# A change to a kernel

A Trainium2 kernel in Tile. Each change is traced through the code before it is run; then its result is given, and at the end why.

## The inputs

From the reference program:

~~~python
D_MODEL = 1024
BATCH = 1
SEQ = 256
DEPTH = 1
PLE_DIM = 256
N_DIFF_HEADS = 8
DIFF_HEAD_DIM = 64
DIFF_V_DIM = 2 * DIFF_HEAD_DIM
N_RET_HEADS = 4
RET_KEY_DIM = 128
RET_VAL_DIM = 2 * RET_KEY_DIM
D_FF = 4 * D_MODEL
Q_BLOCK = 128
RET_CHUNK = 128
EPS = 1e-6
DIFF_QK_W = N_DIFF_HEADS * 2 * DIFF_HEAD_DIM
DIFF_V_W = N_DIFF_HEADS * DIFF_V_DIM
RET_QK_W = N_RET_HEADS * RET_KEY_DIM
RET_V_W = N_RET_HEADS * RET_VAL_DIM
IN_SPLITS = (DIFF_QK_W, DIFF_QK_W, DIFF_V_W,
             RET_QK_W, RET_QK_W, RET_V_W, RET_V_W,
             D_MODEL, D_MODEL)
D_IN = sum(IN_SPLITS)
N_MIXERS = 2
MLSTM_HEADS = 4
MLSTM_DQK = D_MODEL // (2 * MLSTM_HEADS)
MLSTM_DV = D_MODEL // MLSTM_HEADS
MLSTM_QK = MLSTM_HEADS * MLSTM_DQK
MLSTM_V = MLSTM_HEADS * MLSTM_DV
MLSTM_IN = 2 * MLSTM_QK + 2 * MLSTM_V + 2 * MLSTM_HEADS
CHUNK = 64
SCONV_WIDTH = D_MODEL
CONV_K = 3
D_FF_2 = 2816
_drawn_inputs = setup_inputs
def setup_inputs(seed=0):
    out = dict(first_inputs(seed))
    for name, value in second_inputs(seed + 1).items():
        if name != "x":
            out[name + "_2"] = value
    return out
def setup_inputs(seed=0):
    import zlib
    import numpy as np
    out = dict(_drawn_inputs(seed))
    spreads = {}
    factors = {'lam_k1': 3.012,
     'lam_q2': 3.145,
     'g_diff_sub': 4.529,
     'g_ple': 29.309,
     'l0_mlstm_head_norm_2': 5.396,
     'l0_norm_ffn_2': 4.13,
     'l0_ffn_conv_b_2': 4.197,
     'final_norm_2': 8.725,
     'g_ret_sub': 6.646}
    for name, (base, spread) in spreads.items():
        noise = np.random.default_rng([zlib.crc32(name.encode()), seed]).standard_normal(out[name].shape)
        drawn = base * np.exp(spread * noise) if base else spread * noise
        out[name] = __import__('jax').numpy.asarray(drawn.astype(out[name].dtype))
    for name, factor in factors.items():
        out[name] = (out[name] * factor).astype(out[name].dtype)
    return out
~~~

## The kernel

This version passes the check below. Parts that the changes do not touch are left out, as marked.

~~~python
import math
from contextlib import ExitStack
import numpy as np
import concourse.bass as bass
import concourse.tile as tile
from concourse import mybir
from concourse._compat import with_exitstack
F32 = mybir.dt.float32
F32R = mybir.dt.float32r
ACTF = mybir.ActivationFunctionType
ALU = mybir.AluOpType
AXX = mybir.AxisListType.X
P = 128
T = 256
D = 1024
EPS = 1e-6
LAM_INIT = 0.8 - 0.6 * math.exp(-0.3 * 0)
LNEXP = "natural_log_exp_and_others"
NBUF = 6
NRAW = 4
NWARM = 9
NRAWUP = 2
JOINT = (("q0", "k0"), ("wo0", "wo1"), ("f1_0", "f1_1"), ("pg0", "pg1"), ("mq0", "mk0"), ("mw0", "mw1"), ("ug0", "uv0"))
NUP = 2816 // 256
NPAR = 65 + 176 + 2
PAD = 32
GAINS = [
# ... lines 28 to 30 left out
def _plan():
    slabs = []
    index = {}
    def slab(name, w, k0, nk, cl):
        index[name] = len(slabs)
        slabs.append((name, w, k0, nk, cl))
    for j in (0,):
        slab("q0", "w_in", 0, 8, 0)
        slab("k0", "w_in", 0, 8, 1024)
    for j in range(4):
# ... lines 41 to 82 left out
def _rows(slab):
    name, w, k0, nk, cl = slab
    return ((0, 1), (2, 3, 4), (5, 6, 7)) if name == "mv0" else (tuple(range(nk // 2)), tuple(range(nk // 2, nk)))
def _width(slab):
    return 264 if slab[0] == "mv0" else 2048 // slab[3]
def _place(name):
    n = name[0:2]
    if n == "dn" or name in ("va0", "va1", "vr2", "vr3", "gr1", "mv1", "mv2"):
        return 1, 1
    if n in ("va", "vr", "gr", "mv", "mo"):
        return 3, 3
    if n == "wp":
        return 0, 2
    return 3, 1
def _steps(ks, m):
    ks = list(ks)
    cuts = {(4, 0): (2, 2), (4, 1): (1, 3), (2, 0): (2,), (2, 1): (2,), (3, 0): (1, 2), (3, 1): (3,)}[len(ks), m]
    steps = []
    for n in cuts:
        steps += [(q, k) for q in range(3) for k in ks[:n]]
        ks = ks[n:]
    return steps
@with_exitstack
def block_kernel(ctx: ExitStack, tc: tile.TileContext, I, out):
    nc = tc.nc
    V, S, TE = nc.vector, nc.scalar, nc.tensor
    const = ctx.enter_context(tc.tile_pool(name="const", bufs=1))
    wpool = ctx.enter_context(tc.tile_pool(name="w", bufs=3))
    big = ctx.enter_context(tc.tile_pool(name="big", bufs=11))
    work = ctx.enter_context(tc.tile_pool(name="work", bufs=2))
    psum = ctx.enter_context(tc.tile_pool(name="psum", bufs=4, space=bass.MemoryType.PSUM))
    def bigt(name, dt=F32, cols=2048, place=0):
        return big.tile([P, 2112], dt, tag="big", name=name)[:, 16 * place:16 * place + cols]
    def c8(t):
        return t.rearrange("p (c t) -> p c t", t=T)
    def mmbank(name):
        return psum.tile([P, 512], F32, tag="mm", name=name)
    def aux(name):
        return psum.tile([P, 512], F32, tag="aux", name=name)
    def wk(name, cols, tag=None, bufs=2, parts=P):
        return work.tile([parts, cols], F32, tag=tag or name, name=name, bufs=bufs)
    def b2(ap):
        return ap.unsqueeze(1).to_broadcast([P, 2, T])
    def pr(ap):
        return ap.rearrange("p (c t) -> p c t", c=2)
    slabs, index, order = _plan()
    NS = len(slabs)
# ... lines 130 to 134 left out
    def geometry(i):
        return len(_rows(slabs[i])[0]), _width(slabs[i])
    def dma_to(n):
        while state["dma"] < min(n, len(order)):
            i, s = order[state["dma"]]
            name = slabs[i][0]
            kk, cw = len(_rows(slabs[i])[s]), _width(slabs[i])
            raw = wpool.tile([P, 1024], F32, tag="raw", name=f"raw_{name}_{s}", bufs=NRAW)
            v = raw[:, 0:kk * cw].rearrange("p (k n) -> p k n", k=kk)
            nc.sync.dma_start(out=raw[:, 0:kk * cw], in_=I["w"][state["dma"], :, 0:kk * cw])
            raw_t[i, s] = v
            state["dma"] += 1
    def slot_of(tag, i, s):
        name = slabs[i][0]
        kk, cw = len(_rows(slabs[i])[s]), _width(slabs[i])
        pitch = -(-cw // 64) * 64
        sh = 16 * _place(name)[tag == "lo"]
        t = wpool.tile([P, 1088], F32R, tag=tag, name=f"{tag}_{name}_{s}", bufs=NBUF)
        return t[:, sh:sh + kk * pitch].rearrange("p (k n) -> p k n", k=kk)[:, :, 0:cw]
    def high_to(n):
        while state["high"] < min(n, len(order)):
            i, s = order[state["high"]]
            dma_to(state["high"] + 1)
            hi_t[i, s] = slot_of("hi", i, s)
            S.activation(hi_t[i, s], raw_t[i, s], ACTF.Copy)
            state["high"] += 1
    def split_to(n):
        while state["split"] < min(n, len(order)):
            i, s = order[state["split"]]
            high_to(state["split"] + 1)
            raw = raw_t.pop((i, s))
            lo_t[i, s] = slot_of("lo", i, s)
            V.tensor_tensor(out=lo_t[i, s], in0=raw, in1=hi_t[i, s].bitcast(F32), op=ALU.subtract)
            state["split"] += 1
            dma_to(state["split"] + NRAW)
    def advance(gen):
        try:
            next(gen)
            return True
        except StopIteration:
            return False
    def slot():
        high_to(state["done"] + NBUF)
        pending[:] = [(i, g) for i, g in pending if advance(g)]
        split_to(state["done"] + NBUF)
        while state["done"] < len(order) and order[state["done"]] in used:
            state["done"] += 1
    STAT = 10 ** 6
    def drain(upto=None):
        while True:
            now = [(i, g) for i, g in pending if upto is None or i <= upto]
            if not now:
                return
            for e in now:
                if not advance(e[1]):
                    pending.remove(e)
    def later(i, f):
        def gen():
            r = f()
            if r is not None:
                yield from r
        pending.append((i, gen()))
    def need(i, s):
        split_to(order.index((i, s)) + 1)
    def pe_b(ps, i, xh, xl, ks, m, start, stop):
        kk = geometry(i)[0]
        o = ps[:, m * T:(m + 1) * T]
        sl = slice(m * P, (m + 1) * P)
        steps = _steps(ks, m)
        for n, (q, k) in enumerate(steps):
            wv = (lo_t if q == 2 else hi_t)[i, k // kk]
            TE.matmul(o, lhsT=wv[:, k % kk, sl], rhs=(xl if q == 1 else xh)[:, k, :], start=start and n == 0,
                      stop=stop and n == len(steps) - 1, skip_group_check=True)
    def pe_a(ps, i, xh, xl, ks, t, start, stop):
        o = ps[:, t * T:(t + 1) * T]
        ts = slice(t * P, (t + 1) * P)
        steps = _steps(ks, t)
        for n, (q, k) in enumerate(steps):
            wv = (lo_t if q == 2 else hi_t)[i, k // 4]
            TE.matmul(o, lhsT=(xl if q == 1 else xh)[:, k, ts], rhs=wv[:, k % 4, :], start=start and n == 0,
                      stop=stop and n == len(steps) - 1, skip_group_check=True)
    hooks_pe, hooks_post, hooks_mid = {}, {}, {}
    def at(name, pe=None, post=None, off=0, mid=False):
        i = index[name] + off
        if mid:
            hooks_mid.setdefault(i, []).append((pe, post))
            return
        if pe:
            hooks_pe.setdefault(i, []).append(pe)
        if post:
            hooks_post.setdefault(i, []).append(post)
    def after(i, *posts):
        if i in hooks_pe:
            drain(i - 1)
            for f in hooks_pe.pop(i):
                f()
        slot()
        for f in list(posts) + hooks_post.pop(i, []):
            later(i, f)
# ... lines 234 to 247 left out
    def step_b(name, xh, xl, post):
        i = index[name]
        ps = mmbank(f"ps_{name}")
        def piece(s):
            for m in range(2):
                pe_b(ps, i, xh, xl, range(4 * s, 4 * s + 4), m, s == 0 and m == 0, s == 1 and m == 1)
        halves(i, piece)
        after(i, lambda: post(ps))
    def step_a(name, xh, xl, post):
        i = index[name]
        ps = mmbank(f"ps_{name}")
        def piece(s):
            for t in range(2):
                pe_a(ps, i, xh, xl, range(4 * s, 4 * s + 4), t, s == 0 and t == 0, s == 1 and t == 1)
        halves(i, piece)
        after(i, lambda: post(ps))
    def step_wide(name, xh, xl):
        i = index[name]
        cw = _width(slabs[i])
        pss = [mmbank(f"ps_{name}_0"), aux(f"ps_{name}_1")]
        def piece(s):
            for t in range(2):
                ts = slice(t * P, (t + 1) * P)
                ks = _rows(slabs[i])[s]
                for q, k in _steps(ks, t):
                    TE.matmul(pss[t][:, 0:cw], lhsT=(xl if q == 1 else xh)[:, k, ts],
                              rhs=(lo_t if q == 2 else hi_t)[i, s][:, k - ks[0], :], start=k == 0 and q == 0,
                              stop=k == 7 and q == 2, skip_group_check=True)
        halves(i, piece)
        after(i)
        return pss
    def joint(names, xh, xl, stat_pe, stat_post, posts, early=None, wait=1):
        idx = [index[n] for n in names]
        pss = [mmbank(f"ps_{n}") for n in names]
        def stat():
            drain()
            stat_pe()
            stat_post()
        def tail():
            if early is None:
                stat()
            for i, ps, post in zip(idx, pss, posts):
                later(i, lambda ps=ps, post=post: post(ps))
            for i in idx:
                for f in hooks_post.pop(i, []):
                    later(i, f)
# ... lines 294 to 297 left out
                    pe_b(ps, i, xh, xl, ks, m, ks[0] == 0 and m == 0, ks[0] == 6 and m == 1)
                if ks[0] != 4:
                    used.add((i, ks[0] // 4))
                if i == idx[1] and ks[0] == early:
                    stat()
                if ks[0] != 6 or i == idx[0]:
                    slot()
        for i in idx:
            if i in hooks_pe:
                for f in hooks_pe.pop(i):
                    f()
        if wait:
            slot()
            tails.append((idx[1] + wait, tail))
        else:
            slot()
            tail()
    with tc.manual_schedule():
        S.preload_act_table_set(LNEXP)
        x = bigt("x0")
        xT = c8(x)
        par = const.tile([P, NPAR + PAD], F32, name="par")[:, 0:NPAR]
        nc.scalar.dma_start(out=par[:, 0:8], in_=I["par"][:, 0:8])
        first = [wpool.tile([P, 1024], F32, tag="raw", name=f"raw_{n}", bufs=NRAW) for n in range(4)]
        for c in range(4):
            nc.sync.dma_start(out=x[:, c * 512:(c + 1) * 512], in_=I["x_cols"][:, c * 512:(c + 1) * 512])
            for n in (c // 2 * 2, c // 2 * 2 + 1):
                cs = slice(c % 2 * 512, c % 2 * 512 + 512)
                nc.sync.dma_start(out=first[n][:, cs], in_=I["w"][n, :, cs])
        nc.sync.dma_start(out=par[:, 8:NPAR], in_=I["par"][:, 8:NPAR])
        state["dma"] = 4
        dma_to(5)
        ones = const.tile([P, P], F32, name="ones")
        V.memset(ones, 1.0 / D)
        epst = const.tile([P, 1], F32, name="epst")
        V.memset(epst, EPS)
        warm = aux("warm")
        for _ in range(NWARM):
            TE.matmul(warm[:, 0:P], lhsT=ones, rhs=ones, start=True, stop=True)
        ident = const.tile([P, P], F32, name="ident")
        nc.gpsimd.dma_start(out=ident, in_=I["c_ident"])
        lamt = wk("lamt", 768, tag="lg")[:, 0:T].rearrange("p (j d) -> p j d", j=4)
        cD = bigt("cD")
        maskT = const.tile([P, 384], F32, name="maskT")
        def newton(v, y0, w, name, out_t=None, parts=P, eps=EPS):
            t = wk(f"nt_{name}", w, tag=f"nt{w}", parts=parts, bufs=1)
            V.tensor_tensor(out=t, in0=y0, in1=y0, op=ALU.mult)
            V.scalar_tensor_tensor(out=t, in0=v, scalar=eps, in1=t, op0=ALU.add, op1=ALU.mult)
            V.tensor_scalar(out=t, in0=t, scalar1=-0.5, scalar2=1.5, op0=ALU.mult, op1=ALU.add)
            r = out_t if out_t is not None else wk(f"nr_{name}", w, tag=f"nr{w}", parts=parts, bufs=1 if w == T else 2)
            V.tensor_tensor(out=r, in0=t, in1=y0, op=ALU.mult)
            return r
        def rs_act(v, w, name, parts=P):
            y0 = wk(f"y0_{name}", w, tag=f"y0{w}", parts=parts)
            S.activation(y0, v, ACTF.Ln, bias=epst[0:parts, :])
            S.activation(y0, y0, ACTF.Exp, scale=-0.5)
            return y0
        hh, hl = bigt("hh", F32R), bigt("hl", F32R)
        hhv, hlv = c8(hh), c8(hl)
        goff = _offsets()
        def gcol(n, c=0):
            return par[:, goff[n] + c:goff[n] + c + 1]
        sqt = {}
        def sq_new(key):
            sqt[key] = wk(f"sqa_{key}", 512, tag="sqb" if key == "n5" else "sqa", bufs=1)
        def sq_add(key, src, j, scale=None):
            dst = sqt[key] if j == 0 else wk(f"sq_{key}_{j}", 512, tag="sq512", bufs=2)
            if scale is None:
                S.activation(dst, src, ACTF.Square)
            else:
                for c in range(2):
                    S.activation(dst[:, c * T:(c + 1) * T], src[:, c, :], ACTF.Square, scale=scale(2 * j + c))
            if j:
                V.tensor_tensor(out=sqt[key], in0=sqt[key], in1=dst, op=ALU.add)
            if j == 3:
                s = wk(f"sqs_{key}", T, tag="ssb" if key == "n5" else "ssa", bufs=1)
                V.tensor_tensor(out=s, in0=sqt[key][:, 0:T], in1=sqt[key][:, T:512], op=ALU.add)
                sqt[key] = s
        def split_gain(src, hv, lv, j, g, cs=(0, 1)):
            for c in cs:
                S.activation(hv[:, 2 * j + c, :], src[:, c, :], ACTF.Copy, scale=g(2 * j + c))
            for c in cs:
                V.scalar_tensor_tensor(out=lv[:, 2 * j + c, :], in0=src[:, c, :], scalar=g(2 * j + c),
                                       in1=hv[:, 2 * j + c, :].bitcast(F32), op0=ALU.mult, op1=ALU.subtract)
        def split_plain(src, hv, lv):
            S.activation(hv, src, ACTF.Copy)
            yield
            V.tensor_tensor(out=lv, in0=src, in1=hv.bitcast(F32), op=ALU.subtract)
        r1 = wk("r1", T, bufs=1)
        r1q = wk("r1q", T, bufs=1)
        r1c = wk("r1c", 2, bufs=1)
        lam = wk("lam", 1, bufs=1)
        def x_split(j, cs=(0, 1)):
            split_gain(xT[:, 2 * j:2 * j + 2, :], hhv, hlv, j, lambda c: gcol("g_mix", c), cs)
        sq_new("n1")
        for n in range(4):
            for tag, d in (("hi", hi_t), ("lo", lo_t)):
                d[order[n]] = slot_of(tag, *order[n])
        def first_split(n, ks):
            rv, hv, lv = first[n].rearrange("p (k n) -> p k n", k=4)[:, ks, :], hi_t[order[n]][:, ks, :], lo_t[order[n]][:, ks, :]
            S.activation(hv, rv, ACTF.Copy)
            V.tensor_tensor(out=lv, in0=rv, in1=hv.bitcast(F32), op=ALU.subtract)
        for k in range(2):
            x_split(0, (k,))
            first_split(0, slice(k, k + 1))
        first_split(1, slice(0, 2))
        for c in range(1, 4):
            x_split(c)
            sq_add("n1", x[:, (c - 1) * 512:c * 512], c - 1)
            for n in (c // 2 * 2, c // 2 * 2 + 1):
                first_split(n, slice(c % 2 * 2, c % 2 * 2 + 2))
        sq_add("n1", x[:, 1536:2048], 3)
        state["high"] = state["split"] = 4
        split_to(6)
        store = {}
        def r1_pe():
            pv = aux("pv_n1")
            TE.matmul(pv[:, 0:T], lhsT=ones, rhs=sqt["n1"], start=True, stop=True)
            store["pv1"] = pv
        def r1_post():
            pv = store.pop("pv1")
            y0 = rs_act(pv[:, 0:T], T, "n1")
            newton(pv[:, 0:T], y0, T, "n1", r1)
            V.tensor_scalar(out=r1q, in0=r1, scalar1=0.125, scalar2=None, op0=ALU.mult)
        def col_pe(key, r):
            def f():
                pc = aux(f"pc_{key}")
                for t in range(2):
                    TE.transpose(pc[:, t * P:(t + 1) * P], r[:, t * P:(t + 1) * P], ident)
                store[key] = pc
            return f
        def col_post(key, rc):
            def f():
                pc = store.pop(key)
                V.tensor_copy(rc, pc[:, 0:T].rearrange("p (t n) -> p t n", n=P)[:, :, 0])
            return f
        qt, kt = {}, {}
        def post_q(j):
            def f(ps):
                qt[j] = wk(f"qt{j}", 512, tag="qt", bufs=2)
                V.tensor_tensor(out=pr(qt[j]), in0=pr(ps), in1=b2(r1q), op=ALU.mult)
            return f
        def post_k(j):
            def f(ps):
                kt[j] = wk(f"kt{j}", 512, tag="kt", bufs=3)
                V.tensor_tensor(out=pr(kt[j]), in0=pr(ps), in1=b2(r1), op=ALU.mult)
            return f
        def post_tok(dst, j, rc):
            def f(ps):
                for t in range(2):
                    S.activation(dst[:, t, j * T:(j + 1) * T], ps[:, t * T:(t + 1) * T], ACTF.Copy, scale=rc[:, t:t + 1])
            return f
        def post_tok_split(dh, dl, j, rc, o):
            def f(ps):
                for t in range(2):
                    S.activation(dh[:, t, o:o + T], ps[:, t * T:(t + 1) * T], ACTF.Copy, scale=rc[:, t:t + 1])
                yield
                for t in range(2):
                    V.scalar_tensor_tensor(out=dl[:, t, o:o + T], in0=ps[:, t * T:(t + 1) * T], scalar=rc[:, t:t + 1],
                                           in1=dh[:, t, o:o + T].bitcast(F32), op0=ALU.mult, op1=ALU.subtract)
            return f
        def weighed(ps, w, name):
            s_ = wk(f"w_{name}", 384, tag="a")
            V.tensor_tensor(out=s_, in0=ps[:, 0:384], in1=w, op=ALU.mult)
            sp = work.tile([P, 768], F32R, tag="lg", name=f"ws_{name}", bufs=2)
            sh, sl = sp[:, 0:384], sp[:, 384:768]
            S.activation(sh, s_, ACTF.Copy)
            V.tensor_tensor(out=sl, in0=s_, in1=sh.bitcast(F32), op=ALU.subtract)
            return sh, sl
        def mix(o, sp, blocks):
            for q, (c, vh, vl) in enumerate(blocks):
                h_, l_ = sp[0][:, c:c + P], sp[1][:, c:c + P]
                TE.matmul(o, lhsT=h_, rhs=vh, start=q == 0, stop=False)
                TE.matmul(o, lhsT=l_, rhs=vh, start=False, stop=False)
                TE.matmul(o, lhsT=h_, rhs=vl, start=False, stop=q == len(blocks) - 1)
        def post_scaled(dst, j, r):
            def f(ps):
                V.tensor_tensor(out=dst[:, 2 * j:2 * j + 2, :], in0=pr(ps), in1=b2(r), op=ALU.mult)
            return f
        def lam_calc():
            pl = wk("pl", T, tag="nt256", bufs=1)[:, 0:64]
            sl_ = wk("sl", 2, bufs=1)
            for j in range(2):
                V.tensor_tensor(out=pl, in0=lamt[:, 2 * j, :], in1=lamt[:, 2 * j + 1, :], op=ALU.mult)
                V.tensor_reduce(out=sl_[:, j:j + 1], in_=pl, op=ALU.add, axis=AXX)
            S.activation(sl_, sl_, ACTF.Exp)
            V.tensor_tensor(out=lam, in0=sl_[:, 0:1], in1=sl_[:, 1:2], op=ALU.subtract)
            V.tensor_scalar(out=lam, in0=lam, scalar1=LAM_INIT, scalar2=None, op0=ALU.add)
            gd = wk("gd", 1, bufs=1)
            V.tensor_scalar(out=gd, in0=gcol("g_diff_sub"), scalar1=1.0 - LAM_INIT, scalar2=None, op0=ALU.mult)
            store["gd"] = gd
        va = bigt("va").rearrange("p (t n) -> p t n", t=2)
        yah, yal = bigt("yah", F32R), bigt("yal", F32R)
        yahv, yalv = c8(yah), c8(yal)
        def attention(h, base):
            st = {}
            slope = 2.0 ** (-8.0 * (h + 1) / 8)
            def s0_pe():
                q, k = qt[h // 2], kt[h // 2]
                c0 = (h % 2) * T
                st["sc"] = [aux(f"sc{h}_{c}") for c in range(2)]
                for o, n, qo in ((0, T, P), (T, P, 0)):
                    for c in range(2):
                        r = slice(64 * c, 64 * c + 64)
                        TE.matmul(st["sc"][c][:, o:o + n], lhsT=q[r, c0 + qo:c0 + qo + P], rhs=k[r, c0:c0 + n],
                                  start=True, stop=True)
            def s0_post():
                lg = wk(f"lg{h}", 768, tag="lg", bufs=2).rearrange("p (c n) -> p c n", c=2)
                for c in range(2):
                    V.scalar_tensor_tensor(out=lg[:, c, :], in0=cD[:, 0:384], scalar=slope, in1=st["sc"][c][:, 0:384],
                                           op0=ALU.mult, op1=ALU.add)
                nm = wk(f"nm{h}", 4, tag="nm")
                V.tensor_reduce(out=nm[:, 0:2], in_=lg[:, :, 0:T], op=ALU.max, axis=AXX, negate=True)
                V.tensor_reduce(out=nm[:, 2:4], in_=lg[:, :, T:384], op=ALU.max, axis=AXX, negate=True)
                del st["sc"]
                yield
                sm = wk(f"sm{h}", 4, tag="sm")
                for b, sl in ((0, slice(0, T)), (2, slice(T, 384))):
                    for c in range(2):
                        S.activation(lg[:, c, sl], lg[:, c, sl], ACTF.Exp, bias=nm[:, b + c:b + c + 1],
                                     accum_out=sm[:, b + c:b + c + 1])
                st["lg"], st["sm"] = lg, sm
            def s0b_post():
                lg, sm = st.pop("lg"), st.pop("sm")
                V.reciprocal(out=sm, in_=sm)
                V.tensor_scalar(out=sm[:, 1:4:2], in0=sm[:, 1:4:2], scalar1=lam, scalar2=None, op0=ALU.mult)
                a = wk(f"a{h}", 384, tag="a")
                for b, sl in ((0, slice(0, T)), (2, slice(T, 384))):
                    V.tensor_scalar(out=lg[:, 1, sl], in0=lg[:, 1, sl], scalar1=sm[:, b + 1:b + 2], scalar2=None, op0=ALU.mult)
                    V.scalar_tensor_tensor(out=a[:, sl], in0=lg[:, 0, sl], scalar=sm[:, b:b + 1], in1=lg[:, 1, sl],
                                           op0=ALU.mult, op1=ALU.subtract)
                st["a"] = a
            def s1_pe():
                a = st.pop("a")
                pa = aux(f"pa{h}")
                TE.transpose(pa[:, 0:P], a[:, T:384], ident)
                TE.transpose(pa[:, P:T], a[:, 0:P], ident)
                TE.transpose(pa[:, T:384], a[:, P:T], ident)
                st["pa"] = pa
            def s1_post():
                at_ = wk(f"aT{h}", 384, tag="aT")
                S.copy(at_, st.pop("pa")[:, 0:384])
                st["aT"] = at_
            def s2_pe():
                at_ = st.pop("aT")
                py = aux(f"py{h}")
                hs = slice(h * P, (h + 1) * P)
                TE.matmul(py[:, 0:P], lhsT=at_[:, 0:P], rhs=va[:, 0, hs], start=True, stop=True)
                TE.matmul(py[:, P:T], lhsT=at_[:, P:T], rhs=va[:, 0, hs], start=True, stop=False)
                TE.matmul(py[:, P:T], lhsT=at_[:, T:384], rhs=va[:, 1, hs], start=False, stop=True)
                st["py"] = py
            def s2_post():
                py = st.pop("py")
                y = wk(f"ya{h}", T, tag="ya")
                S.copy(y, py[:, 0:T])
                ss = wk(f"ass{h}", 2, tag="ss2")
                jk = wk(f"ysq{h}", T, tag="ysq")
                for t in range(2):
                    ts = slice(t * P, (t + 1) * P)
                    S.activation(jk[:, ts], py[:, ts], ACTF.Square, scale=P ** -0.5, accum_out=ss[:, t:t + 1])
                y0 = rs_act(ss, 2, f"a{h}")
                yield
                rs = newton(ss, y0, 2, f"a{h}")
                for t in range(2):
                    ts = slice(t * P, (t + 1) * P)
                    V.tensor_scalar(out=y[:, ts], in0=y[:, ts], scalar1=rs[:, t:t + 1], scalar2=None, op0=ALU.mult)
                st["y"] = y
            def s3_pe():
                y = st.pop("y")
                pt = aux(f"pyt{h}")
                for t in range(2):
                    ts = slice(t * P, (t + 1) * P)
                    TE.transpose(pt[:, ts], y[:, ts], ident)
                st["pt"] = pt
            def s3_post():
                pt = st.pop("pt")
                S.activation(yahv[:, h, :], pt[:, 0:T], ACTF.Copy, scale=store["gd"])
                yield
                V.scalar_tensor_tensor(out=yalv[:, h, :], in0=pt[:, 0:T], scalar=store["gd"],
                                       in1=yahv[:, h, :].bitcast(F32), op0=ALU.mult, op1=ALU.subtract)
            at("q0", s0_pe, s0_post, base)
            at("q0", None, s0b_post, base + 1)
            at("q0", s1_pe, s1_post, base + 2)
            at("q0", s2_pe, s2_post, base + 3)
            at("q0", s3_pe, s3_post, base + 5)
        for h, base in enumerate((3, 5, 8, 10, 12, 14, 16, 17)):
            attention(h, base)
        def retention(h, base):
            st = {}
            def r0_pe():
                ps = aux(f"rs{h}")
                TE.matmul(ps[:, 0:T], lhsT=krt[:, h, 0:P], rhs=qrt[:, h, :], start=True, stop=True)
                TE.matmul(ps[:, T:384], lhsT=krt[:, h, P:T], rhs=qrt[:, h, P:T], start=True, stop=True)
                st["ps"] = ps
            def r0_post():
                st["s"] = weighed(st.pop("ps"), cD[:, 384 * (h + 1):384 * (h + 2)], f"r{h}")
            def r1_pe_():
                s_ = st.pop("s")
                py = aux(f"ry{h}")
                hs = slice(h * T, (h + 1) * T)
                mix(py[:, 0:T], s_, [(0, vrh[:, 0, hs], vrl[:, 0, hs])])
                mix(py[:, T:512], s_, [(P, vrh[:, 0, hs], vrl[:, 0, hs]), (T, vrh[:, 1, hs], vrl[:, 1, hs])])
                st["py"] = py
            def r1_post_():
                py = pr(st.pop("py"))
                ss = wk(f"rss{h}", 2, tag="ss2")
                jk = wk(f"rsq{h}", T, tag="ysq")
                S.copy(yn[:, :, h * T:(h + 1) * T], py)
                for t in range(2):
                    S.activation(jk, py[:, t, :], ACTF.Square, scale=T ** -0.5, accum_out=ss[:, t:t + 1])
                y0 = rs_act(ss, 2, f"r{h}")
                yield
                newton(ss, y0, 2, f"r{h}", rsr[:, 2 * h:2 * h + 2])
            at("q0", r0_pe, r0_post, base)
            at("q0", r1_pe_, r1_post_, base + 1)
        for h, base in enumerate((18, 20, 21, 22)):
            retention(h, base)
        at("va1", None, lam_calc)
        i, ps0 = index["q0"], [mmbank(f"ps_{n}") for n in ("q0", "k0")]
        for c in range(4):
            for j in range(2):
                for m in range(2):
                    pe_b(ps0[j], i + j, hhv, hlv, range(2 * c, 2 * c + 2), m, c == 0 and m == 0, c == 3 and m == 1)
                if c % 2:
                    used.add((i + j, c // 2))
                    slot()
        def r1_tail():
            drain()
            r1_pe()
            r1_post()
            for j, post in enumerate((post_q(0), post_k(0))):
                later(i, lambda j=j, post=post: post(ps0[j]))
        tails.append((i + 2, r1_tail))
        nc.sync.dma_start(out=cD[:, 0:384], in_=I["c_mask"][:, 0:384])
        nc.gpsimd.dma_start(out=lamt, in_=I["lam"].rearrange("p (j d) -> p j d", j=4))
        step_a("va0", hhv, hlv, lambda ps: store.update(va0=ps))
        def r1c_tail():
            col_pe("c1", r1)()
            later(i, col_post("c1", r1c))
            later(i, lambda: post_tok(va, 0, r1c)(store.pop("va0")))
        tails.append((i + 3, r1c_tail))
        for j in range(1, 4):
            step_a(f"va{j}", hhv, hlv, post_tok(va, j, r1c))
        nc.sync.dma_start(out=cD[:, 384:1920], in_=I["c_mask"][:, 384:1920])
        nc.sync.dma_start(out=maskT, in_=I["c_mask"][:, 1920:2304])
        for j in range(1, 4):
            step_b(f"q{j}", hhv, hlv, post_q(j))
            step_b(f"k{j}", hhv, hlv, post_k(j))
        qk = bigt("qkr")
        qrt, krt = c8(qk)[:, 0:4, :], c8(qk)[:, 4:8, :]
        for j in range(2):
            step_b(f"qr{j}", hhv, hlv, post_scaled(qrt, j, r1))
        for j in range(2):
            step_b(f"kr{j}", hhv, hlv, post_scaled(krt, j, r1))
        vrh, vrl = (bigt(n, F32R).rearrange("p (t n) -> p t n", t=2) for n in ("vrh", "vrl"))
        yn = bigt("yn").rearrange("p (t n) -> p t n", t=2)
        rsr = wk("rsr", 8, bufs=1)
        for j in range(4):
            step_a(f"vr{j}", hhv, hlv, post_tok_split(vrh, vrl, j, r1c, j * T))
        gr, ga = bigt("gr").rearrange("p (t n) -> p t n", t=2), c8(bigt("ga"))
        def silu_gr():
            for t in range(2):
                S.activation(gr[:, t, :], gr[:, t, :], ACTF.Silu)
        def gate_tok(y, j, c, gate):
            hs = slice(j * T, (j + 1) * T)
            for t in range(2):
                V.scalar_tensor_tensor(out=y[:, t, hs], in0=y[:, t, hs], scalar=c[:, 2 * j + t:2 * j + t + 1],
                                       in1=gate[:, t, hs], op0=ALU.mult, op1=ALU.mult)
        def turn_pe(y, j, key):
            pt = aux(f"tu_{key}{j}")
            for d in range(2):
                for t in range(2):
                    TE.transpose(pt[:, d * T + t * P:d * T + (t + 1) * P], y[:, t, j * T + d * P:j * T + (d + 1) * P], ident)
            store[f"tu_{key}{j}"] = pr(pt)
        def turn_post(hv, lv, j, key, g):
            split_gain(store.pop(f"tu_{key}{j}"), hv, lv, j, lambda c: gcol(g, c))
        def yr_alloc():
            store["yrh"], store["yrl"] = c8(bigt("yrh", F32R)), c8(bigt("yrl", F32R))
        def sig(dst, js):
            def f():
                for j in js:
                    S.activation(dst[:, 2 * j:2 * j + 2, :], dst[:, 2 * j:2 * j + 2, :], ACTF.Sigmoid)
            return f
        at("ga2", None, silu_gr)
        at("ga3", None, yr_alloc)
        for j, n in enumerate(("ga2", "ga3", "gb0", "gb1")):
            at(n, None, lambda j=j: gate_tok(yn, j, rsr, gr))
        for j, n in enumerate(("ga3", "gb0", "gb1", "gb2")):
            at(n, lambda j=j: turn_pe(yn, j, "r"),
               lambda j=j: turn_post(store["yrh"], store["yrl"], j, "r", "g_ret_sub"))
        at("gb1", None, sig(ga, range(4)))
        for j in range(4):
            step_a(f"gr{j}", hhv, hlv, post_tok(gr, j, r1c))
        for j in range(4):
            step_b(f"ga{j}", hhv, hlv, post_scaled(ga, j, r1))
        gb = c8(bigt("gb"))
        at("gb2", None, sig(gb, range(3)))
        at("gb3", None, sig(gb, range(3, 4)))
        at("gb3", None, lambda: S.preload_act_table_set(LNEXP) and None)
        for j in range(4):
            step_b(f"gb{j}", hhv, hlv, post_scaled(gb, j, r1))
        yrhv, yrlv = store["yrh"], store["yrl"]
        mh, ml = bigt("mh", F32R), bigt("ml", F32R)
        mhv, mlv = c8(mh), c8(ml)
        mx = {}
        def post_wd(j):
            def f(ps):
                mx[j] = wk(f"mx{j}", 768, tag="lg")[:, 0:512]
                V.tensor_tensor(out=pr(mx[j]), in0=pr(ps), in1=ga[:, 2 * j:2 * j + 2, :], op=ALU.mult)
            return f
        def post_wr(j):
            def f(ps):
                t = gb[:, 2 * j:2 * j + 2, :]
                V.tensor_tensor(out=t, in0=pr(ps), in1=t, op=ALU.mult)
                m = pr(mx.pop(j))
                V.tensor_tensor(out=m, in0=m, in1=t, op=ALU.add)
                yield
                yield from split_plain(m, mhv[:, 2 * j:2 * j + 2, :], mlv[:, 2 * j:2 * j + 2, :])
            return f
        drain()
        for j in range(4):
            step_b(f"wd{j}", yahv, yalv, post_wd(j))
            step_b(f"wr{j}", yrhv, yrlv, post_wr(j))
        h2h, h2l = c8(bigt("h2h", F32R)), c8(bigt("h2l", F32R))
        def nop():
            return None
        def post_res(key, j, hv, lv, g, r=None):
            def f(ps):
                xp = xT[:, 2 * j:2 * j + 2, :]
                if r is None:
                    V.tensor_tensor(out=xp, in0=pr(ps), in1=xp, op=ALU.add)
                else:
                    t = wk(f"pr_{key}{j}", 768, tag="lg")[:, 0:512]
                    V.tensor_tensor(out=pr(t), in0=pr(ps), in1=b2(r), op=ALU.mult)
                    V.tensor_tensor(out=xp, in0=xp, in1=pr(t), op=ALU.add)
                yield
                split_gain(xp, hv, lv, j, lambda c: gcol(g, c))
                later(STAT, lambda: sq_add(key, xp, j))
            return f
        sq_new("n2")
        drain(STAT - 1)
        joint(["wo0", "wo1"], mhv, mlv, nop, nop, [post_res("n2", j, h2h, h2l, "g_mlp") for j in (0, 1)])
        for j in (2, 3):
            step_b(f"wo{j}", mhv, mlv, post_res("n2", j, h2h, h2l, "g_mlp"))
        r2 = wk("r2", T, tag="r1", bufs=1)
        def r2_pe_():
            pv = aux("pv_n2")
            TE.matmul(pv[:, 0:T], lhsT=ones, rhs=sqt["n2"], start=True, stop=True)
            store["pv2"] = pv
        def r2_post_():
            pv = store.pop("pv2")
            y0 = wk("y0_n2", T, tag="y0256")
            S.activation(y0, pv[:, 0:T], ACTF.Ln, bias=epst)
            S.activation(y0, y0, ACTF.Exp, scale=-1.0)
            V.scalar_tensor_tensor(out=r2, in0=pv[:, 0:T], scalar=EPS, in1=y0, op0=ALU.add, op1=ALU.mult)
            V.tensor_scalar(out=r2, in0=r2, scalar1=-1.0, scalar2=2.0, op0=ALU.mult, op1=ALU.add)
            V.tensor_tensor(out=r2, in0=r2, in1=y0, op=ALU.mult)
        ah, al = {}, {}
        def post_f1(j):
            def f(ps):
                if j % 4 == 0:
                    ah[j // 4], al[j // 4] = c8(bigt(f"ah{j}", F32R)), c8(bigt(f"al{j}", F32R))
                r = wk(f"rl{j}", 512, tag="sq512", bufs=2)
                a = wk(f"ra{j}", 768, tag="lg")[:, 0:512]
                S.activation(r, ps, ACTF.Relu)
                yield
                V.scalar_tensor_tensor(out=a, in0=ps, scalar=0.0, in1=r, op0=ALU.max, op1=ALU.mult)
                yield
                jj = j % 4
                yield from split_plain(pr(a), ah[j // 4][:, 2 * jj:2 * jj + 2, :], al[j // 4][:, 2 * jj:2 * jj + 2, :])
            return f
        drain(STAT - 1)
        joint(["f1_0", "f1_1"], h2h, h2l, r2_pe_, r2_post_, [post_f1(0), post_f1(1)])
        for j in range(2, 16):
            step_b(f"f1_{j}", h2h, h2l, post_f1(j))
        pn = wk("pn", 512, tag="qt")
        nc.sync.dma_start(out=pn, in_=I["p_cols"])
        pTh, pTl = (pr(work.tile([P, 512], F32R, tag="kt", name=n, bufs=3)) for n in ("pTh", "pTl"))
        at("f2_0_1", None, lambda: split_plain(pr(pn), pTh, pTl))
        h3h, h3l = c8(bigt("h3h", F32R)), c8(bigt("h3l", F32R))
        sq_new("n3")
        drain()
        for j in range(4):
            ps = mmbank(f"ps_f2_{j}")
            for kg in range(4):
                i = index[f"f2_{j}_{kg}"]
                def piece(s):
                    for m in range(2):
                        pe_b(ps, i, ah[kg], al[kg], range(4 * s, 4 * s + 4), m, kg == 0 and s == 0 and m == 0,
                             kg == 3 and s == 1 and m == 1)
                halves(i, piece)
                after(i, *([lambda j=j, ps=ps: post_res("n3", j, h3h, h3l, "g_ple", r2)(ps)] if kg == 3 else []))
        pw = c8(bigt("pw"))
        r3 = wk("r3", T, tag="r1q", bufs=1)
        i = index["wp"]
        need(i, 0)
        need(i, 1)
        for j in range(4):
            ps = mmbank(f"ps_wp{j}")
            for m in range(2):
                o = ps[:, m * T:(m + 1) * T]
                sl = slice((2 * j + m) * P, (2 * j + m + 1) * P)
                for k in range(2):
                    hv, lv = hi_t[i, k], lo_t[i, k]
                    TE.matmul(o, lhsT=hv[:, 0, sl], rhs=pTh[:, k, :], start=k == 0, stop=False)
                    TE.matmul(o, lhsT=hv[:, 0, sl], rhs=pTl[:, k, :], start=False, stop=False)
                    TE.matmul(o, lhsT=lv[:, 0, sl], rhs=pTh[:, k, :], start=False, stop=k == 1)
            later(i, lambda j=j, ps=ps: S.copy(pw[:, 2 * j:2 * j + 2, :], pr(ps)) and None)
            if j == 1:
                slot()
        used |= {(i, 0), (i, 1)}
        drain()
        slot()
        def r3_pe():
            pv = aux("pv_n3")
            TE.matmul(pv[:, 0:T], lhsT=ones, rhs=sqt["n3"], start=True, stop=True)
            store["pv3"] = pv
        def r3_post():
            pv = store.pop("pv3")
            y0 = rs_act(pv[:, 0:T], T, "n3")
            newton(pv[:, 0:T], y0, T, "n3", r3)
# ... lines 819 to 840 left out
        def squares(xp, j):
            for _ in range((2, 2, 1, 0)[j]):
                yield
            while store.get("squared", 0) < j:
                yield
            store["squared"] = j + 1
            sq_add("n4", xp, j)
            sq_add("n5", xp, j, scale=lambda c: gcol("g_final", c))
# ... lines 849 to 856 left out
        def r4_pe():
            pv = aux("pv_n4")
            TE.matmul(pv[:, 0:T], lhsT=ones, rhs=sqt["n4"], start=True, stop=True)
            TE.matmul(pv[:, T:512], lhsT=ones, rhs=sqt["n5"], start=True, stop=True)
            store["pv4"] = pv
# ... lines 862 to 874 left out
        def r4_late():
            m4 = store.pop("m4")
            y0 = rs_act(m4, T, "n4")
            yield
            newton(m4, y0, T, "n4", r4)
# ... lines 880 to 883 left out
        def gates0(pss):
            for t in range(2):
                for q in range(2):
                    S.activation(gtokv[:, t, 32 * q:32 * q + 4], pss[t][:, T + 4 * q:T + 4 * q + 4], ACTF.Copy, scale=rrc[:, t:t + 1])
        def gates1_pe():
            pg = aux("pg_t")
            for t in range(2):
                TE.transpose(pg[0:64, t * P:(t + 1) * P], gtokv[:, t, :], ident)
            gt["pg"] = pg
# ... lines 893 to 904 left out
        def gates2():
# ... lines 906 to 917 left out
            mp = work.tile([P, 512], F32R, tag="qt", name="mp", bufs=2)[0:4, :]
# ... lines 919 to 921 left out
        def gates3_pe():
            pa = aux("pa_g")
            for t in range(2):
                for q, src in enumerate((gt["a"], gt["me"][:, T:512])):
                    TE.transpose(pa[:, 8 * q + 4 * t:8 * q + 4 * t + 4], src[:, t * P:(t + 1) * P], ident[0:4, 0:4])
            gt["pa"] = pa
        def gates3_post():
            ac = wk("acol", 16, bufs=1)
            V.tensor_copy(ac, gt.pop("pa")[:, 0:16])
            gt["ac"] = ac
        dm = bigt("dm").rearrange("p (h n) -> p h n", h=4)
        pick = const.tile([P, 512], F32R, name="pick")[0:4, :]
        S.activation(pick.rearrange("p (h n) -> p h n", h=4), ident[0:4, 0:4].unsqueeze(2).to_broadcast([4, 4, P]), ACTF.Copy)
        def decay_pe(j):
            pm = aux(f"mm{j}")
            for c in range(2):
                h = 2 * j + c
                sel = pick[:, h * P:(h + 1) * P]
                TE.matmul(pm[:, c * T:(c + 1) * T], lhsT=sel, rhs=gt["mp"][:, 0:T], start=True, stop=False)
                TE.matmul(pm[:, c * T:(c + 1) * T], lhsT=sel, rhs=gt["mp"][:, T:512], start=False, stop=True)
            gt[f"pm{j}"] = pm
        def decay_post(j):
            pm, ac = gt.pop(f"pm{j}"), gt["ac"]
            for c in range(2):
                h = 2 * j + c
                for o, n, q, a in ((0, T, 0, ac[:, h:h + 1]), (T, P, P, ac[:, 4 + h:5 + h])):
                    V.scalar_tensor_tensor(out=dm[:, h, o:o + n], in0=pm[:, c * T + q:c * T + q + n], scalar=a,
                                           in1=maskT[:, o:o + n], op0=ALU.subtract, op1=ALU.max)
            yield
            d = dm[:, 2 * j:2 * j + 2, 0:384]
            S.activation(d, d, ACTF.Exp, scale=-1.0)
# ... lines 953 to 961 left out
        def mlstm(h, n0, n1):
            st = {}
            va_, dc = ((0, T), (2, 0))[h % 2]
            def h0_pe():
                ps = aux(f"ms{h}")
                TE.matmul(ps[:, 0:T], lhsT=mkt[:, h, 0:P], rhs=mqt[:, h, :], start=True, stop=True)
                TE.matmul(ps[:, T:384], lhsT=mkt[:, h, P:T], rhs=mqt[:, h, P:T], start=True, stop=True)
                st["ps"] = ps
            def h0_post():
                if h < 2:
                    yield
                st["d"] = weighed(st.pop("ps"), dm[:, h, 0:384], f"m{h}")
            def h1_pe():
                d = st.pop("d")
                vs = slice(514 * (h // 2) + T * (h % 2), 514 * (h // 2) + T * (h % 2) + 258)
                py = [(mmbank if h == 1 else aux)(f"my{h}_{t}") for t in range(2)]
                mix(py[0][:, 0:258], d, [(0, mvh[:, 0, vs], mvl[:, 0, vs])])
                mix(py[1][:, 0:258], d, [(P, mvh[:, 0, vs], mvl[:, 0, vs]), (T, mvh[:, 1, vs], mvl[:, 1, vs])])
                st["py"] = py
            def h1_post():
# ... lines 982 to 998 left out
                yield
                rs = newton(v, y0, 2, f"m{h}")
                V.tensor_tensor(out=mc[:, 2 * h:2 * h + 2], in0=q, in1=rs, op=ALU.mult)
            at(n0, h0_pe, h0_post)
            at(n1, h1_pe, h1_post)
        def xnorm():
            for c in range(8):
                V.scalar_tensor_tensor(out=xT[:, c, :], in0=xT[:, c, :], scalar=gcol("g_final", c), in1=r4,
                                       op0=ALU.mult, op1=ALU.mult)
        def mv0_tail(pss):
            col_pe("c5", rr)()
            i = index["mq1"]
            later(i, col_post("c5", rrc))
            later(i, lambda: gates0(pss))
            later(i, lambda: post_halves(mvh, mvl, rrc, [pss[t][:, 0:T] for t in range(2)]))
        def post_halves(dh, dl, rc, pts):
            for t in range(2):
                S.activation(dh[:, t, 0:T], pts[t], ACTF.Copy, scale=rc[:, t:t + 1])
            yield
            for t in range(2):
                V.scalar_tensor_tensor(out=dl[:, t, 0:T], in0=pts[t], scalar=rc[:, t:t + 1], in1=dh[:, t, 0:T].bitcast(F32),
                                       op0=ALU.mult, op1=ALU.subtract)
# ... lines 1021 to 1023 left out
        at("mo0", None, r4_late)
        for j, n in enumerate(("mv2", "mv2")):
            at(n, lambda j=j: decay_pe(j), lambda j=j: decay_post(j))
        mlstm(2, "mv3", "mo0")
# ... lines 1028 to 1041 left out
        def post_mo(j):
            def f(ps):
                for t in range(2):
                    S.activation(og[:, t, j * T:(j + 1) * T], ps[:, t * T:(t + 1) * T], ACTF.Copy if j < 2 else ACTF.Sigmoid,
                                 scale=rrc[:, t:t + 1])
                if j == 3:
                    S.preload_act_table_set(LNEXP)
            return f
        def og01():
            for t in range(2):
                S.activation(og[:, t, 0:512], og[:, t, 0:512], ACTF.Sigmoid)
# ... lines 1053 to 1067 left out
        def r6_pe():
            pv = aux("pv_n6")
            TE.matmul(pv[:, 0:T], lhsT=ones, rhs=sqt["n6"], start=True, stop=True)
            store["pv6"] = pv
        cvt = par[:, goff["conv"]:goff["conv"] + 176]
        def r6_post():
            pv = store.pop("pv6")
            y0 = rs_act(pv[:, 0:T], T, "n6")
            newton(pv[:, 0:T], y0, T, "n6", r6)
            for j in range(4):
                later(0, lambda j=j: h7_split(j))
        gh, gl = {}, {}
        h7h, h7l = c8(bigt("h7h", F32R)), c8(bigt("h7l", F32R))
        def h7_split(j):
            for _ in range(j):
                yield
            s2 = slice(2 * j, 2 * j + 2)
            t = pr(wk(f"h7_{j}", 768, tag="lg")[:, 0:512])
            for c in range(2):
                V.scalar_tensor_tensor(out=t[:, c, :], in0=xT[:, 2 * j + c, :], scalar=gcol("l0_norm_ffn_2", 2 * j + c), in1=r6,
                                       op0=ALU.mult, op1=ALU.mult)
            yield
            yield from split_plain(t, h7h[:, s2, :], h7l[:, s2, :])
# ... lines 1091 to 1110 left out
        def post_ug(j):
            def f(ps):
                yield from conv(ps, 2 * j, 2 * j, f"g{j}")
                y = ug[j] = pr(ring[:, (2 * j) % 4, :])
                S.activation(y, y, ACTF.Silu)
                if j == NUP - 1:
                    S.preload_act_table_set(LNEXP)
            return f
        def post_uv(j):
            def f(ps):
                yield from conv(ps, 22 + 2 * j, 2 * j + 1, f"v{j}")
                y = pr(ring[:, (2 * j + 1) % 4, :])
                V.tensor_tensor(out=y, in0=ug.pop(j), in1=y, op=ALU.mult)
                yield
                b, r = divmod(2 * j, 8)
                if r == 0:
                    gh[b], gl[b] = c8(bigt(f"gh{b}", F32R)), c8(bigt(f"gl{b}", F32R, place=2))
                yield from split_plain(y, gh[b][:, r:r + 2, :], gl[b][:, r:r + 2, :])
            return f
        xtok = bigt("xtok").rearrange("p (t d) -> p t d", t=2)
        def xtok_pe(t, n):
            def f():
                pt = aux(f"xt{t}{n}")
                for c in range(4):
                    TE.transpose(pt[:, c * P:(c + 1) * P], xT[:, 4 * n + c, t * P:(t + 1) * P], ident)
                store[f"xt{t}{n}"] = pt
            return f
        def xtok_post(t, n):
            def f():
                S.copy(xtok[:, t, n * 512:(n + 1) * 512], store.pop(f"xt{t}{n}"))
            return f
# ... lines 1142 to 1145 left out
        for j in range(1, NUP):
            if j == NRAWUP:
                drain(0)
            hv, lv = (h6h, h6l) if j < NRAWUP else (h7h, h7l)
            step_b(f"ug{j}", hv, lv, post_ug(j))
            step_b(f"uv{j}", hv, lv, post_uv(j))
        gfb = bigt("gfb")[:, 0:D]
        nc.gpsimd.dma_start(out=gfb, in_=I["final_norm_2"].partition_broadcast(P))
        cuts = {0: ((0, 512), (512, 1024)), 1: ((0, 512), (512, 768), (768, 1024))}
        acc = {(t, c): (mmbank if c[0] == 768 else aux)(f"acc{t}_{c[0]}") for t in range(2) for c in cuts[t]}
        NK = 22
        LATE = 4
        def pe_down(parts, t, c, f, turn):
            ts = slice(t * P, (t + 1) * P)
            o = acc[t, c][:, f - c[0]:f - c[0] + T]
            steps = [((q + turn) % 3, p) for q in range(3) for p in parts]
            for n, (q, (i, s)) in enumerate(steps):
                k = 2 * (i - index["dn0"]) + s
                b, r = divmod(k, 8)
                TE.matmul(o, lhsT=(gl if q == 1 else gh)[b][:, r, ts], rhs=(lo_t if q == 2 else hi_t)[i, s][:, 0, f:f + T],
                          start=k == 0 and n == 0 and f == c[0], stop=k == NK - 1 and n == len(steps) - 1 and f + T == c[1],
                          skip_group_check=True)
# ... lines 1168 to 1184 left out
        def summed(t, q):
            c0, c1 = cuts[t][q]
            xs = xtok[:, t, c0:c1]
            V.tensor_tensor(out=xs, in0=acc[t, (c0, c1)][:, 0:c1 - c0], in1=xs, op=ALU.add)
            jk = wk(f"fj{t}{q}", 512, tag="sq512", bufs=2)
            S.activation(jk[:, 0:c1 - c0], xs, ACTF.Square, scale=1.0 / 32.0, accum_out=fs[:, 3 * t + q:3 * t + q + 1])
        def total(t, q):
            f = fs[:, 3 * t + q:3 * t + q + 1]
            V.scalar_tensor_tensor(out=f, in0=fs[:, 3 * t + q - 1:3 * t + q], scalar=EPS if q == 1 else 0.0, in1=f,
                                   op0=ALU.add, op1=ALU.add)
            return f
        def gained(t, n):
            xs = xtok[:, t, n * 512:(n + 1) * 512]
            V.tensor_tensor(out=xs, in0=xs, in1=gfb[:, n * 512:(n + 1) * 512], op=ALU.mult)
        def rough(v, t):
            y0 = wk(f"fy{t}", 1)
            S.activation(y0, v, ACTF.Ln)
            S.activation(y0, y0, ACTF.Exp, scale=-0.5)
            return y0
        def refined(v, y0, t):
            r = wk(f"fr{t}", 1)
            V.tensor_scalar(out=r, in0=y0, scalar1=y0, scalar2=v, op0=ALU.mult, op1=ALU.mult)
            V.tensor_scalar(out=r, in0=r, scalar1=-0.5, scalar2=1.5, op0=ALU.mult, op1=ALU.add)
            V.tensor_tensor(out=r, in0=r, in1=y0, op=ALU.mult)
            return r
        def scaled_act(t, n, r):
            ns = slice(n * 512, (n + 1) * 512)
            S.activation(xtok[:, t, ns], xtok[:, t, ns], ACTF.Copy, scale=r)
            nc.sync.dma_start(out=out[0, t * P:(t + 1) * P, ns], in_=xtok[:, t, ns])
        def scaled_dve(t, n, r):
            ns = slice(n * 512, (n + 1) * 512)
            V.tensor_scalar(out=xtok[:, t, ns], in0=xtok[:, t, ns], scalar1=r, scalar2=None, op0=ALU.mult)
            nc.sync.dma_start(out=out[0, t * P:(t + 1) * P, ns], in_=xtok[:, t, ns])
# ... lines 1218 to 1252 left out
def _offsets():
    off, o = {}, 0
    for n, r in GAINS + [("conv", 176), ("gates", 2)]:
        off[n] = o
        o += r
    assert o == NPAR
    return off
def _columns(a):
    return np.asarray(a).reshape(-1, P).T
def _packed(inputs):
# ... lines 1263 to 1269 left out
    slabs, _, order = _plan()
    w = np.zeros((len(order), P, 1024), np.float32)
    for h, (i, s) in enumerate(order):
        name, key, k0, nk, cl = slabs[i]
        ks, cw = _rows(slabs[i])[s], _width(slabs[i])
        kk = len(ks)
        m = f[key][0] if f[key].ndim == 3 else f[key]
        rows = m[(k0 + ks[0]) * P:(k0 + ks[0] + kk) * P]
        cols = rows[:, cl:cl + cw] if name != "mv0" else np.concatenate([rows[:, cl:cl + T], rows[:, 3072:3080]], axis=1)
        w[h, :, 0:kk * cw] = cols.reshape(kk, P, cw).transpose(1, 0, 2).reshape(P, kk * cw)
    return {
# ... lines 1281 to 1287 left out
def kernel(**inputs):
# ... lines 1289 to 1292 left out
    for name, a in (_packed(inputs) | _constants()).items():
        a = np.ascontiguousarray(a)
        arrays[f"in_{name}_dram"] = a
        args[name] = nc.dram_tensor(f"in_{name}_dram", a.shape, mybir.dt.from_np(a.dtype), kind="ExternalInput").ap()
    out = nc.dram_tensor("out_0_dram", (1, T, D), F32, kind="ExternalOutput").ap()
# ... lines 1298 to 1302 left out
~~~

## The check

Each version is built for the chip and then run in the instruction-level simulator with its race detector on. The run must end, and the outputs must be finite and agree with the reference within bounds. A version can fail by a data race, a semaphore race, a deadlock, NaN or inf, wrong values, a read of memory that it has not written, or a refusal by the build. The simulator fills memory that was never written with NaN and refuses most reads of bytes that still belong to an earlier tile. Tile gives a tile its slot at its first write; tiles of one tag take their slots in the order in which the code first writes them, while other ready work may be reordered; a deadlock over slots is found when the kernel is built.

## Change 1, to the kernel above

~~~diff
--- before.py
+++ after.py
@@ -495,7 +495,7 @@
             def s0_pe():
                 q, k = qt[h // 2], kt[h // 2]
                 c0 = (h % 2) * T
-                st["sc"] = [aux(f"sc{h}_{c}") for c in range(2)]
+                st["sc"] = [mmbank(f"sc{h}_{c}") for c in range(2)]
                 for o, n, qo in ((0, T, P), (T, P, 0)):
                     for c in range(2):
                         r = slice(64 * c, 64 * c + 64)
@@ -578,14 +578,14 @@
             at("q0", s0_pe, s0_post, base)
             at("q0", None, s0b_post, base + 1)
             at("q0", s1_pe, s1_post, base + 2)
-            at("q0", s2_pe, s2_post, base + 3)
-            at("q0", s3_pe, s3_post, base + 5)
-        for h, base in enumerate((3, 5, 8, 10, 12, 14, 16, 17)):
-            attention(h, base)
+            at("q0", s2_pe, s2_post, base + 4)
+            at("q0", s3_pe, s3_post, base + 6)
+        for h in range(8):
+            attention(h, 4 + 2 * h)
         def retention(h, base):
             st = {}
             def r0_pe():
-                ps = aux(f"rs{h}")
+                ps = mmbank(f"rs{h}")
                 TE.matmul(ps[:, 0:T], lhsT=krt[:, h, 0:P], rhs=qrt[:, h, :], start=True, stop=True)
                 TE.matmul(ps[:, T:384], lhsT=krt[:, h, P:T], rhs=qrt[:, h, P:T], start=True, stop=True)
                 st["ps"] = ps
@@ -609,8 +609,8 @@
                 yield
                 newton(ss, y0, 2, f"r{h}", rsr[:, 2 * h:2 * h + 2])
             at("q0", r0_pe, r0_post, base)
-            at("q0", r1_pe_, r1_post_, base + 1)
-        for h, base in enumerate((18, 20, 21, 22)):
+            at("q0", r1_pe_, r1_post_, base + 2)
+        for h, base in enumerate((20, 20, 22, 22)):
             retention(h, base)
         at("va1", None, lam_calc)
         i, ps0 = index["q0"], [mmbank(f"ps_{n}") for n in ("q0", "k0")]
~~~

### Trace

**Step 1. The diff, hunk by hunk.**
- Hunk 1: `sc{h}_0` and `sc{h}_1` move from PSUM tag `aux` (4 banks) to tag `mm` (4 banks), shape still [128, 512] fp32.
- Hunk 2: `s2` moves from base+3 to base+4 and `s3` from base+5 to base+6. Attention bases become 4, 6, 8, 10, 12, 14, 16, 18. `rs{h}` moves to tag `mm`.
- Hunk 3: retention's second stage moves from base+1 to base+2, and the bases become 20, 20, 22, 22.
- Work tags whose tiles now overlap differently: `lg`, `a`, `aT`, `ya`, `ss2`, `ysq`, `y02`, `nt2`, `nr2`, `qt`, `kt`. `big` is affected through `yah`, `yn` and `gr`. No shapes change.

**Step 2. Step numbers.** `_plan` and `halves` are partly or wholly left out. The printed order of the step calls gives q0=0, k0=1, va0..3=2..5, q1=6, k1=7, q2=8, k2=9, q3=10, k3=11, qr 12-13, kr 14-15, vr 16-19, gr 20-23, ga 24-27, taking `index` to follow it. Inside `after(i)` the sequence is `drain(i - 1)`, the PE hooks, `slot()`, then `later(i, f)` for the posts.

**Step 3. Are q and k ready, and not overwritten?** Head 0 at 4 reads `qt[0]`, which `r1_tail` (at 2) queues and the drain emits. Head 2 at 8 needs `kt[1]` from step 7, and `drain(7)` emits it first. Head 4 at 12 needs steps 8 and 9; head 6 at 16 needs 10 and 11. `qt3` (post of step 10) takes `qt1`'s slot, whose last reader is head 3's `s0_pe` at hook 10, before the post is queued. `qt2` (post of 8) follows head 1's read at 6. Both hold. `lam` comes from `va1` at 3, before `s0b_post` at 5.

**Step 4. PSUM tag `mm`.** At hook 4 the live tiles are `ps_va2`, `sc0_0` and `sc0_1`; `drain(3)` has emitted the posts of everything older. `ps_va3` makes four, and the posts of step 4 read the first three. At 22 the live ones are `ps_gr2`, `rs2`, `rs3`, then `ps_gr3`: four again. The middle trips have the same count, so no further bank is asked for.

**Step 5. PSUM tag `aux`.** The busiest place is 22. Head 6's `s3_pe` (16+6), head 7's `s2_pe` (18+4) and two `r1_pe_` write `pyt6`, `py7`, `ry0`, `ry1`. These are four tiles in four banks, with older ones consumed by `drain(21)`. At 20 there are `pyt5`, `py6`, `pa7`. Fits.

**Step 6. `big`.** First writes run x, cD, hh, hl, va, yah, yal, qkr, vrh, vrl: ten. `gr` is now eleventh (post at 20) and `yn` twelfth (post at 22). Does `yn` wait on something later? It can take `va`'s slot, whose last reader is head 7's `s2_pe` at hook 22, emitted before that post. That much is safe. `ga` at 24 follows `r0_pe` of head 3 at 22, the last read of `qkr`.

**Step 7. `lg`, `a`, `aT`, `ya`.** `ws_r0` and `ws_r1` are written at 20 and read by `mix` at hook 22; `ws_r2` and `ws_r3` follow in the posts of 22. `a7` is read at hook 20, before `w_r0`. `aT{h}` is written at base+2 and read at base+4, with the next one written afterwards. `y{h}` goes from base+4 to base+6 in the same way. Two slots are enough for each.

**Step 8. `ss2` and `y02` at step 22.** Both have `bufs=2`, the default of `wk`. Which posts are queued at 22? In order of registration after `post_tok` for gr2: `s3_post` of head 6, `s2_post` of head 7, `r1_post_` of heads 0 and 1, `r0_post` of heads 2 and 3.

`later` wraps each in a generator. `slot()` executes `pending[:] = [(i, g) for i, g in pending if advance(g)]`, taking each to its next yield once per round; `drain` goes round by round too. In the first round:
- `s2_post` 7: `ss = wk(f"ass{h}", 2, tag="ss2")`, two Squares with `accum_out`, then `y0 = rs_act(...)`, then `yield`. Slot A of `ss2` holds `ass7` and slot A of `y02` holds `y0_a7`. The reader, `newton(ss, y0, 2, ...)`, is after the yield.
- `r1_post_` 0: `rss0` and `y0_r0` in slots B, then yield. Its `newton` is also after the yield.
- `r1_post_` 1: `rss1` and `y0_r1` are a third tile of each tag. The first write of `rss1` is ScalarE's Square with `accum_out`. It must wait for the release of `ass7`, meaning VectorE's `newton` for a7, which the code emits only in the second round.

**Step 9. Is that only a delay, or a cycle?** VectorE could run a7's `newton` if nothing before it in its order depended on the blocked ScalarE. The same first round goes on with `r0_post` 2, a plain function without a yield. `weighed` emits VectorE's `tensor_tensor` into `s_`, ScalarE's `S.activation(sh, s_, ACTF.Copy)`, then VectorE's `V.tensor_tensor(out=sl, in0=s_, in1=sh.bitcast(F32), op=ALU.subtract)`. That last one waits on `sh`.

On ScalarE, `sh` stands behind `rss1`'s Square. On VectorE, a7's `newton` stands behind the `sl` subtract. The chain is: `rss1` Square → release of `ass7` → `newton` a7 → (VectorE order) `sl` of r2 → `sh` of r2 → (ScalarE order) `rss1` Square. It closes. The Trainium skill's PSUM page gives ScalarE and VectorE strict FIFO queues, so neither can pass its blocked head once the code's order is issued under `manual_schedule`.

**Step 10. Does the earlier schedule's count fit this limit?** There `s2` fell at 6, 8, 11, 13, 15, 17, 19, 20 and `r1_post_` at 19, 21, 22, 23. At most two coincided (19: head 6 and retention 0). The new schedule has three at 22, so the limit is crossed for the first time here. At 24 only `rss2` and `rss3` meet.

**Step 11. Could a hidden drain in `halves` separate them?** `drain(upto)` advances all listed entries once per pass too, so `rss1` is still reached in the same pass, before a7's second advance. `halves` is left out, but `drain`, `slot` and `later` are printed in full, and either route gives the same order.

**Step 12. Weighing.** Data order, PSUM banks, `big` and operand legality close on the printed lines; no new operand form appears. The fault is the three-way overlap on `ss2` and `y02` at step 22, a cycle between ScalarE and VectorE. It does not depend on timing if the engines keep the code's order; it would dissolve only if the scheduler moved a7's `newton` ahead of `sl`. The forecast is a slot deadlock found while building.

Verdict before the run: it deadlocks (chance of passing: 8 in 100).

### Result

The version deadlocked.

~~~text
DeadlockException: Deadlock detected!
Tile raw_ga3_1_2211 (needed by I-2212, InstDMACopy from kernel.py::144) is waiting for a slot of tag 'raw' of pool 'w' (bufs=4); all of that tag's slots are held by raw_ga1_1_2007, raw_ga2_0_2046, raw_ga2_1_2079, raw_ga3_0_2142.
Tile rss1_2191 (needed by I-2194, InstActivation from kernel.py::607) is waiting for a slot of tag 'ss2' of pool 'work' (bufs=2); all of that tag's slots are held by ass7_2176, rss0_2183.
If the tiles on a line above must be live at the same time, raise bufs= for their tag or give some of them another tag.
  line 1298, in kernel: with tile.TileContext(nc) as tc:
~~~

## Trying a fix

Step 9 already found this fault: the message's `rss1_2191`, third tile of `ss2` (bufs=2), waits behind `ass7_2176` and `rss0_2183`, whose `newton` reads follow the yields. A repair must free one slot earlier; `r1_post_` can, without raising `bufs=` on tags that left-out lines may share.

~~~diff
--- before.py
+++ after.py
@@ -607,5 +607,4 @@
                     S.activation(jk, py[:, t, :], ACTF.Square, scale=T ** -0.5, accum_out=ss[:, t:t + 1])
                 y0 = rs_act(ss, 2, f"r{h}")
-                yield
                 newton(ss, y0, 2, f"r{h}", rsr[:, 2 * h:2 * h + 2])
             at("q0", r0_pe, r0_post, base)
~~~

`newton` of head 0 now stands before `rss1`'s Square in code order, so `rss0` and `y0_r0` free one slot of `ss2` and `y02` while `ass7` keeps the other. That `newton` waits only on earlier ScalarE work. No tile or byte is added, and the stage bases stay. The remaining risk is a later overlap in `big`, or in PSUM around steps 22 to 24, that this deadlock hid; the printed counts of four banks fit. Chance of passing: 87 in 100.

The patched version passed the check.

The pass confirms that removing one `yield` opens the cycle. It does not test step 24 apart, and the patched version was not run on a chip. "A repair must free one slot earlier" is too strong: a third slot for both `ss2` and `y02`, or tags of their own for retention's small tiles, would also do; neither was run. The patch cures the fault and keeps every stage's step, but gives up, for all four retention heads, the space between `rs_act` and `newton`. The remark on `bufs=` rests on a guess that left-out lines share these tags. The `yield` in `s2_post` is another place to mend.

## Why change 1 failed

The rule comes from the code: a tile whose reader stands after a `yield` holds its slot through the whole first round, so when the posts of one step open more such tiles than the tag has slots, here the default `bufs=2` of `wk`, the extra one has to wait. The wait is a deadlock when the freeing read of every tile that holds a slot of the tag stands, on its in-order engine, behind work that waits for something behind the blocked write on the blocked engine. Before the change no step held more than two such posts for `ss2` and `y02`.

On a chip. The build stops while the instructions are being ordered, so no program exists and nothing reaches a chip.

The trace in hindsight. Steps 8 and 9 decided it. The message does not report `y02`, equally short. Step 8 is too narrow in that `rss1` must wait for the release of `ass7`, and step 12 in that the cycle would dissolve only if a7's `newton` moved ahead of `sl`: the release of `rss0` serves as well, and the patch that passed uses it. Step 10's count recomputes: the earlier `s2` steps are 6, 8, 11, 13, 15, 17, 19, 20 and `r1_post_` 19, 21, 22, 23, at most two together.

Step 6 is false in "First writes run x, cD, hh, hl": `x_split` writes `hh` and `hl` before the DMA into `cD`, so the order is x, hh, hl, cD; the count of ten stands. Step 2 rested on the left-out `_plan`, and step 11 on the left-out `halves`; the named tiles fit both. The trace did not foresee the `raw` line, which is likely a consequence, since the lo subtract that frees a `raw` tile is also queued on VectorE. The pass of the patched version, which changes no bank and no step, bears out that the PSUM and `big` counts of steps 4 to 6 hid no second deadlock.

To carry over. When stages written as generators are moved to other steps, count for each tag the tiles first written before any of their readers past the `yield` is emitted, and compare with `bufs`. If the count is larger, check whether the freeing instruction sits behind one that waits on the blocked engine.
